# A change to a kernel

A Trainium2 kernel in Tile for eight cores. Each change is traced through the code before it is run; then its result is given, and at the end why.

## The inputs

From the reference program:

~~~python
D_MODEL = 1024
BATCH = 1
SEQ = 512
DEPTH = 2
HEAD_DIM = 64
N_DIFF = 4
DIFF_V = 2 * HEAD_DIM
N_FOX = 8
N_SB = 8
N_BRANCH = 3
D_FF = 2816
Q_BLOCK = 128
EPS = 1e-6
SUBLN_EPS = 1e-5
A_QK = N_DIFF * 2 * HEAD_DIM
W_A = N_DIFF * DIFF_V
W_B = N_FOX * HEAD_DIM
W_C = N_SB * HEAD_DIM
IN_SIZES = (A_QK, A_QK, W_A, W_B, W_B, W_B, N_FOX, W_C, W_C, W_C, N_BRANCH * D_MODEL)
N_IN = 9 * 512 + N_FOX + N_BRANCH * D_MODEL
kernel_name = "hybrid_diff_fox_stickbreak_macaron"
_drawn_inputs = setup_float32
def setup_float32(seed: int = 0) -> dict:
    key = jax.random.key(0)
    ks = jax.random.split(key, 24)
    f32 = jnp.float32
    def nrm(k, shape, fan_in):
        return jax.random.normal(k, shape, f32) * fan_in ** -0.5
    def gain(k, shape):
        return 1.0 + 0.05 * jax.random.normal(k, shape, f32)
    return {
        "x": jax.random.normal(ks[0], (BATCH, SEQ, D_MODEL), f32),
        "ffn1_norm": gain(ks[1], (DEPTH, D_MODEL)),
        "ffn1_w1": nrm(ks[2], (DEPTH, D_MODEL, D_FF), D_MODEL),
        "ffn1_w3": nrm(ks[3], (DEPTH, D_MODEL, D_FF), D_MODEL),
        "ffn1_w2": nrm(ks[4], (DEPTH, D_FF, D_MODEL), D_FF),
        "mix_norm": gain(ks[5], (DEPTH, D_MODEL)),
        "w_in": nrm(ks[6], (DEPTH, D_MODEL, N_IN), D_MODEL),
        "forget_bias": jax.random.uniform(ks[7], (DEPTH, N_FOX), f32, 1.0, 4.0),
        "diff_lq1": 0.1 * jax.random.normal(ks[8], (DEPTH, HEAD_DIM), f32),
        "diff_lk1": 0.1 * jax.random.normal(ks[9], (DEPTH, HEAD_DIM), f32),
        "diff_lq2": 0.1 * jax.random.normal(ks[10], (DEPTH, HEAD_DIM), f32),
        "diff_lk2": 0.1 * jax.random.normal(ks[11], (DEPTH, HEAD_DIM), f32),
        "diff_subln": gain(ks[12], (DEPTH, DIFF_V)),
        "proj_a": nrm(ks[13], (DEPTH, W_A, D_MODEL), W_A),
        "proj_b": nrm(ks[14], (DEPTH, W_B, D_MODEL), W_B),
        "proj_c": nrm(ks[15], (DEPTH, W_C, D_MODEL), W_C),
        "w_out": nrm(ks[16], (DEPTH, D_MODEL, D_MODEL), D_MODEL),
        "ffn2_norm": gain(ks[17], (DEPTH, D_MODEL)),
        "ffn2_w1": nrm(ks[18], (DEPTH, D_MODEL, D_FF), D_MODEL),
        "ffn2_w3": nrm(ks[19], (DEPTH, D_MODEL, D_FF), D_MODEL),
        "ffn2_w2": nrm(ks[20], (DEPTH, D_FF, D_MODEL), D_FF),
        "final_norm": gain(ks[21], (D_MODEL,)),
    }
def setup_float32(seed=0):
    import zlib
    import numpy as np
    out = dict(_drawn_inputs(seed))
    spreads = {}
    factors = {'diff_lq1': 3.531, 'diff_lk2': 3.203}
    for name, (base, spread) in spreads.items():
        noise = np.random.default_rng([zlib.crc32(name.encode()), seed]).standard_normal(out[name].shape)
        drawn = base * np.exp(spread * noise) if base else spread * noise
        out[name] = __import__('jax').numpy.asarray(drawn.astype(out[name].dtype))
    for name, factor in factors.items():
        out[name] = (out[name] * factor).astype(out[name].dtype)
    return out
def setup_inputs():
    return {k: jnp.asarray(v).astype(jnp.bfloat16) for k, v in setup_float32(0).items()}
~~~

## The kernel

This version passes the check below.

~~~python
import math
import concourse.bass as bass
from concourse import mybir
BF = mybir.dt.bfloat16
F32 = mybir.dt.float32
I32 = mybir.dt.int32
OP = mybir.AluOpType
AF = mybir.ActivationFunctionType
AX = mybir.AxisListType
G = [list(range(8))]
ALL8 = ("core_a", "core_b", "hbm")
NEG = -1.0e30
NCH = 4
P = 128
HS = 352
DEPTH = 2
SET_SILU = "silu_and_others"
SET_EXP = "natural_log_exp_and_others"
def input_shard_spec():
    spec = {}
    for f in ("ffn1", "ffn2"):
        spec[f + "_w1"] = (None, None, ALL8)
        spec[f + "_w3"] = (None, None, ALL8)
        spec[f + "_w2"] = (None, ALL8, None)
    for p in ("proj_a", "proj_b", "proj_c"):
        spec[p] = (None, None, ALL8)
    spec["w_out"] = (None, ALL8, None)
    return spec
class Step:
    def __init__(self, eng, dur, deps=(), after=None, lat=0.2, bank=None, n=0, tab=None):
        self.eng, self.dur, self.deps, self.after, self.lat = eng, dur, deps, after, lat
        self.bank, self.n, self.tab = bank, n, tab
class Planner:
    TABLE = 1.3
    KEEP = 2.0
    def __init__(self, banks, load_table):
        self.tab, self.load_table = None, load_table
        self.engine, self.events, self.threads = {}, {}, []
        self.banks = {k: [0.0] * n for k, n in banks.items()}
        self.held, self.now = {k: 0 for k in banks}, 0.0
    def add(self, prio, gen):
        step = next(gen, None)
        if step is not None:
            self.threads.append([prio, gen, step, 0.0])
    def start(self, th):
        step, ready = th[2], th[3]
        if step.after is not None:
            ready = max(step.after, default=0.0)
        for d in step.deps:
            if isinstance(d, float):
                ready = max(ready, d)
            elif d not in self.events:
                return None
            else:
                ready = max(ready, self.events[d])
        if step.n:
            avail = sorted(self.banks[step.bank])
            if len(avail) < step.n:
                return None
            ready = max(ready, avail[step.n - 1])
        t = max(ready, self.engine.get(step.eng, 0.0))
        return t + self.KEEP if step.tab and step.tab != self.tab else t
    def run(self):
        while self.threads:
            best = None
            for th in self.threads:
                t = self.start(th)
                if t is not None and (best is None or (t, th[0]) < best[0]):
                    best = ((t, th[0]), th)
            assert best is not None, "no step can be placed: %s" % [(th[0], th[2].eng, th[2].deps) for th in self.threads]
            (t, _), th = best
            step = th[2]
            if step.n:
                held = self.banks[step.bank]
                held.sort()
                del held[: step.n]
            if step.tab and step.tab != self.tab:
                self.load_table(step.tab)
                self.tab = step.tab
                t += self.TABLE - self.KEEP
            self.now = t
            self.engine[step.eng] = t + step.dur
            self.fin = th[3] = t + step.dur + step.lat
            try:
                th[2] = th[1].send(self.fin)
            except StopIteration:
                self.threads.remove(th)
class Kernel:
    def __init__(self, tc, ins, outs, pool, cpool, psum, pid):
        self.tc, self.nc, self.ins, self.outs = tc, tc.nc, ins, outs
        self.pool, self.cpool, self.psum = pool, cpool, psum
        self.pid = pid
        self.head = pid // 2
        self.half = pid % 2
    def free(self, bank, n=1):
        self.plan.banks[bank].extend([self.plan.fin] * n)
    def set(self, *key):
        self.plan.events[key] = self.plan.fin
    def bank(self, dtype=F32):
        return self.psum.tile([P, 512], dtype, tag="b", bufs=6, name="b")
    def small(self, n=128, dtype=F32):
        return self.psum.tile([P, n], dtype, tag="n", bufs=2, name="n")
    def load_x(self):
        nc, x = self.nc, self.ins["x"]
        xb = self.cpool.tile([P, NCH, P], BF, name="xb")
        flat = x[0].rearrange("(c r t) (b f) -> r (t b) c f", c=NCH, r=8, b=8)
        nc.sync.dma_start(out=xb[:], in_=flat[bass.ds(self.pid, 1)].rearrange("o p c f -> (o p) c f"))
        self.h = self.cpool.tile([P, NCH, P], F32, name="h")
        self.xb = xb
    def consts(self):
        nc, cp = self.nc, self.cpool
        self.ident = cp.tile([P, P], BF, name="ident")
        nc.gpsimd.memset(self.ident[:], 1.0)
        nc.gpsimd.affine_select(out=self.ident[:], in_=self.ident[:], compare_op=OP.is_equal, fill=0.0, base=0, pattern=[[-1, P]], channel_multiplier=1)
        self.bd = cp.tile([P, P], F32, name="bd")
        nc.gpsimd.memset(self.bd[:], 1.0 / 1024.0)
        v = self.bd[:].rearrange("p (t b) -> p t b", b=8)
        nc.gpsimd.affine_select(out=v, in_=v, compare_op=OP.is_ge, fill=0.0, base=0, pattern=[[-8, 16], [0, 8]], channel_multiplier=1)
        nc.gpsimd.affine_select(out=v, in_=v, compare_op=OP.is_ge, fill=0.0, base=7, pattern=[[8, 16], [0, 8]], channel_multiplier=-1)
        self.gm = {}
        self.load_gain("ffn1_norm")
    def load_gain(self, name):
        nc = self.nc
        src = self.ins[name]
        n = 2 if len(src.shape) == 2 else 1
        src = src[:, :] if n == 2 else src[:].unsqueeze(0)
        t = self.cpool.tile([P, n, P], BF, name=f"g_{name}")
        g = src.rearrange("l (b f) -> b l f", b=8)
        for l in range(n):
            nc.scalar.dma_start(out=t[:, l, :], in_=g[:, l, :].unsqueeze(0).broadcast_to([16, 8, P]))
            self.gm[name, l if n == 2 else None] = t[:, l, :]
    def consts2(self):
        nc, cp, ins = self.nc, self.cpool, self.ins
        gp = nc.gpsimd
        self.negtri = cp.tile([P, P], BF, name="negtri")
        gp.memset(self.negtri[:], -1.0)
        gp.affine_select(out=self.negtri[:], in_=self.negtri[:], compare_op=OP.is_ge, fill=0.0, base=0, pattern=[[-1, P]], channel_multiplier=1)
        self.negone = cp.tile([P, P], BF, name="negone")
        gp.memset(self.negone[:], -1.0)
        self.one = cp.tile([P, P], BF, name="one")
        gp.memset(self.one[:], 1.0)
        self.tri32 = cp.tile([P, P], F32, name="tri32")
        gp.memset(self.tri32[:], 1.0)
        gp.affine_select(out=self.tri32[:], in_=self.tri32[:], compare_op=OP.is_ge, fill=0.0, base=0, pattern=[[1, P]], channel_multiplier=-1)
        self.mqk = cp.tile([P, P], BF, name="mqk")
        gp.memset(self.mqk[:], 0.0)
        gp.affine_select(out=self.mqk[:], in_=self.mqk[:], compare_op=OP.is_ge, fill=NEG, base=0, pattern=[[-1, P]], channel_multiplier=1)
        self.mkq = cp.tile([P, P], BF, name="mkq")
        gp.memset(self.mkq[:], 0.0)
        gp.affine_select(out=self.mkq[:], in_=self.mkq[:], compare_op=OP.is_gt, fill=NEG, base=0, pattern=[[1, P]], channel_multiplier=-1)
        self.sel = cp.tile([P, 2, 64], BF, name="sel")
        for s in range(2):
            gp.tensor_copy(self.sel[:, s, :], self.ident[:, bass.ds(self.half * 64, 64)])
        slopes = cp.tile([P, 4], F32, name="slopes")
        for h in range(4):
            gp.memset(slopes[:, h : h + 1], 2.0 ** (-8.0 * (h + 1) / 4))
        self.slope = cp.tile([P, 1], F32, name="slope")
        gp.tensor_copy(self.slope[:], slopes[:, bass.ds(self.head, 1)])
        self.pos = cp.tile([P, 384], BF, name="pos")
        gp.memset(self.pos[:], 0.0)
        self.pf = cp.tile([P, 384], F32, name="pf")
        gp.iota(self.pf[:].rearrange("p (a b) -> p a b", a=3), pattern=[[128, 3], [0, 128]], base=-384, channel_multiplier=0, allow_small_or_imprecise_dtypes=True)
        self.pl = cp.tile([P, 384], F32, name="pl")
        gp.iota(self.pl[:].rearrange("p (a b) -> p a b", a=3), pattern=[[0, 3], [1, 128]], base=0, channel_multiplier=0, allow_small_or_imprecise_dtypes=True)
        self.eps_sub = cp.tile([P, 1], F32, name="eps_sub")
        gp.memset(self.eps_sub[:], 1e-5)
        self.qf, self.qs, self.qd = [], [], []
        for i in range(2):
            a = cp.tile([P, P], BF, name=f"qf{i}")
            gp.memset(a[64:128, :], 0.0)
            gp.memset(a[64:65, :], -1.0)
            gp.memset(a[96:97, :], -1.0)
            self.qf.append(a)
            b = cp.tile([P, P], BF, name=f"qs{i}")
            gp.memset(b[0:64, :], 0.0)
            self.qs.append(b)
            d = cp.tile([P, P], BF, name=f"qd{i}")
            gp.memset(d[0:64, 64:128], 0.0)
            gp.memset(d[64:128, 0:64], 0.0)
            self.qd.append(d)
        self.kf = cp.tile([P, 512], BF, name="kf")
        gp.memset(self.kf[64:128, :], 0.0)
        self.ks = cp.tile([P, 512], BF, name="ks")
        gp.memset(self.ks[0:64, :], 0.0)
        self.kd = cp.tile([P, 512], BF, name="kd")
        self.vd = cp.tile([P, NCH, P], BF, name="vd")
        self.vfs = cp.tile([P, NCH, P], BF, name="vfs")
    def consts3(self):
        nc, cp, ins = self.nc, self.cpool, self.ins
        gp = nc.gpsimd
        vec = {}
        for nm in ("diff_lq1", "diff_lk1", "diff_lq2", "diff_lk2"):
            vec[nm] = cp.tile([P, 2, 64], BF, name=nm)
            nc.scalar.dma_start(out=vec[nm][:].rearrange("p l f -> p (l f)"), in_=ins[nm][:, :].flatten().unsqueeze(0).broadcast_to([P, 128]))
        gb = cp.tile([P, 2], BF, name="subb")
        for l in range(DEPTH):
            nc.scalar.dma_start(out=gb[:, l : l + 1], in_=ins["diff_subln"][l : l + 1, :].rearrange("o d -> d o"))
        fb = cp.tile([P, 16], BF, name="fb")
        nc.scalar.dma_start(out=fb[:], in_=ins["forget_bias"][:, :].flatten().unsqueeze(0).broadcast_to([P, 16]))
        for nm in ("mix_norm", "ffn2_norm", "final_norm"):
            self.load_gain(nm)
        self.lamc, self.subg, self.fb = [], [], []
        self.eye64 = cp.tile([P, 64], BF, name="eye64")
        self.mdf = cp.tile([P, P], BF, name="mdf")
        yield Step("DVE", 0.1, after=[14.0])
        nc.vector.tensor_tensor(self.eye64[:], self.ident[:, 0:64], self.ident[:, 64:128], OP.add)
        yield Step("DVE", 0.7)
        nc.vector.tensor_scalar(self.pos[0:1, :], self.pf[0:1, :], self.slope[0:1, :], None, OP.mult)
        nc.vector.tensor_scalar(self.pos[32:33, :], self.pl[32:33, :], self.slope[32:33, :], None, OP.mult)
        yield Step("DVE", 0.3)
        nc.vector.scalar_tensor_tensor(self.mdf[:], self.pl[:, 0:128], self.slope[:], self.mqk[:], OP.mult, OP.add)
        pr = cp.tile([P, 2, 2, 64], F32, name="lamp")
        s = cp.tile([P, 4], F32, name="lams")
        yield Step("DVE", 0.8)
        nc.vector.tensor_tensor(pr[:, :, 0, :], vec["diff_lq1"][:], vec["diff_lk1"][:], OP.mult)
        nc.vector.tensor_tensor(pr[:, :, 1, :], vec["diff_lq2"][:], vec["diff_lk2"][:], OP.mult)
        nc.vector.reduce_sum(s[:], pr[:].rearrange("p l i f -> p (l i) f"), axis=AX.X)
        for l in range(DEPTH):
            lam_init = 0.8 - 0.6 * math.exp(-0.3 * l)
            g = cp.tile([P, 1], F32, name=f"subg{l}")
            nc.vector.tensor_scalar(g[:], gb[:, l : l + 1], 1.0 - lam_init, None, OP.mult)
            self.subg.append(g)
            f32b = cp.tile([P, 1], F32, name=f"fbo{l}")
            gp.tensor_copy(f32b[:], fb[:, bass.ds(self.pid + l * 8, 1)])
            self.fb.append(f32b)
            w = cp.tile([P, 1], F32, name=f"lamc{l}")
            gp.memset(w[0:64, :], 1.0)
            self.lamc.append(w)
        e = cp.tile([P, 4], F32, name="lame")
        yield Step("ACT", 0.1, deps=[("mix", 0, 0)], tab=SET_EXP)
        nc.scalar.activation(e[:], s[:], AF.Exp)
        yield Step("DVE", 0.2)
        for l in range(DEPTH):
            lam_init = 0.8 - 0.6 * math.exp(-0.3 * l)
            nc.vector.scalar_tensor_tensor(self.lamc[l][64:128, :], e[64:128, 2 * l + 1 : 2 * l + 2], -lam_init, e[64:128, 2 * l : 2 * l + 1], OP.add, OP.subtract)
        self.set("consts")
    def ffn_loads(self, name, l):
        nc, cp, ins = self.nc, self.cpool, self.ins
        slot = {("ffn1", 0): 0, ("ffn2", 0): 1, ("ffn1", 1): 2, ("ffn2", 1): 0}[name, l]
        if slot not in self.wset:
            w1 = cp.tile([P, 8, 384], BF, name=f"w1_{slot}")
            w3 = cp.tile([P, 8, 384], BF, name=f"w3_{slot}")
            w2 = cp.tile([P, 3, 1024], BF, name=f"w2_{slot}")
            for t in (w1, w3):
                nc.vector.memset(t[:, :, HS:384], 0.0)
            nc.vector.memset(w2[96:128, 2, :], 0.0)
            self.wset[slot] = (w1, w3, w2)
        w1, w3, w2 = self.wset[slot]
        s2 = ins[name + "_w2"][l]
        out = []
        for t, nm in ((w1, "_w1"), (w3, "_w3")):
            src = ins[name + nm][l].rearrange("(k p) n -> p k n", p=P)
            for q in range(4):
                out.append((0.55, t[:, 2 * q : 2 * q + 2, 0:HS], src[:, 2 * q : 2 * q + 2, :]))
        for m in range(2):
            out.append((0.8, w2[:, m, :], s2[m * P : m * P + P, :]))
        out.append((0.6, w2[0:96, 2, :], s2[256:352, :]))
        return (w1, w3, w2), out
    def mix_loads(self, l):
        nc, cp, ins = self.nc, self.cpool, self.ins
        w = cp.tile([P, 8, 1160], BF, name=f"win{l}")
        src = ins["w_in"][l].rearrange("(k p) n -> p k n", p=P)
        out = []
        def ld(dst, n, base, idx, step):
            for q in range(0, 8, 4):
                out.append((n / 176, w[:, q : q + 4, dst : dst + n], src[:, q : q + 4, bass.ds(idx * step + base, n)]))
        ld(384, 64, 2048, self.pid, 64)
        ld(448, 64, 3592, self.pid, 64)
        ld(256, 64, 1536, self.pid, 64)
        ld(320, 64, 3080, self.pid, 64)
        ld(128, 128, 512, self.head, 128)
        ld(0, 128, 0, self.head, 128)
        ld(896, 128, 1024, self.head, 128)
        ld(1024, 64, 2560, self.pid, 64)
        ld(1088, 64, 4104, self.pid, 64)
        out.append((0.45, w[:, :, 1152:1160], src[:, :, 3072:3080]))
        for g in range(3):
            ld(512 + g * 128, 128, 4616 + g * 1024, self.pid, 128)
        pa = cp.tile([P, 4, P], BF, name=f"pa{l}")
        out.append((0.73, pa[:], ins["proj_a"][l].rearrange("(h p) n -> p h n", p=P)))
        pb = cp.tile([P, 8, P], BF, name=f"pb{l}")
        self.pads.append(pb[64:128])
        out.append((0.73, pb[0:64], ins["proj_b"][l].rearrange("(h p) n -> p h n", p=64)))
        pc = cp.tile([P, 8, P], BF, name=f"pc{l}")
        self.pads.append(pc[0:64])
        out.append((0.73, pc[64:128], ins["proj_c"][l].rearrange("(h p) n -> p h n", p=64)))
        wo = cp.tile([P, 1024], BF, name=f"wo{l}")
        out.append((0.8, wo[:], ins["w_out"][l]))
        return (w, pa, pb, pc, wo), out
    def loader(self):
        slot = 11.0
        for gap, deps, key, loads in self.loads:
            for dur, dst, src in loads:
                yield Step("SP", 0.05, after=[slot], deps=deps)
                slot = max(slot, self.plan.now) + dur * gap
                ins = self.nc.sync.dma_start(out=dst, in_=src)
                if self.last_pe is not None:
                    info = mybir.DependencyInfo(mybir.DependencyClass.Sync, mybir.DependencyReason.DATA)
                    self.tc.add_manual_dep(ins.ins, self.last_pe.ins.name, info, reason="load pacing")
            self.plan.events[("w",) + key] = self.plan.now + 2.0
    def mm(self, *args, **kw):
        self.last_pe = self.nc.tensor.matmul(*args, **kw)
    def allgather(self, dst, src, c):
        with self.tc.collective(replica_groups=G, shared_outs=[dst], sems=1, stream=f"c{c}") as cc:
            inc = cc.remote_dma_broadcast_einops(dst, src, remote_sem=cc.sems[0], repeat="R p f -> S p R f")
            cc.wait_inc(cc.sems[0], inc, acquire=[dst])
    def reduce_scatter(self, dst, src, c):
        with self.tc.collective(replica_groups=G, shared_outs=[dst], shared_ins=[src], sems=1, stream=f"c{c}") as cc:
            inc = cc.remote_dma_broadcast_einops(dst, src, remote_sem=cc.sems[0], reduce="R (S t) (b f) -> S (t b) f", op=OP.add, sizes={"b": 8})
            cc.wait_inc(cc.sems[0], inc, acquire=[dst], acquire_for_writing=[src])
    def rsqrt(self, ps, n):
        nc, pool = self.nc, self.pool
        v = lambda nm: pool.tile([P, n], F32, tag=nm, bufs=4, name=nm)
        x, y, t, a, b, r = (v(nm) for nm in ("nx", "ny", "nt", "na", "nb", "nr"))
        yield Step("DVE", 0.07)
        nc.vector.tensor_scalar(x[:], ps[:], 1e-6, None, OP.add)
        self.free("n")
        yield Step("DVE", 0.07, lat=0.12)
        nc.vector.tensor_scalar(y[:].bitcast(I32), x[:].bitcast(I32), -0.5, 1597463007.0, OP.mult, OP.add)
        yield Step("DVE", 0.19, lat=0.12)
        if n == 1:
            nc.vector.tensor_scalar(t[:], y[:], y[:], x[:], OP.mult, OP.mult)
        else:
            nc.vector.tensor_tensor(t[:], y[:], y[:], OP.mult)
            nc.vector.tensor_tensor(t[:], t[:], x[:], OP.mult)
        yield Step("DVE", 0.07, lat=0.12)
        nc.vector.tensor_scalar(a[:], t[:], -5.0 / 16, 21.0 / 16, OP.mult, OP.add)
        yield Step("DVE", 0.13, lat=0.12)
        if n == 1:
            nc.vector.tensor_scalar(b[:], a[:], t[:], -35.0 / 16, OP.mult, OP.add)
        else:
            nc.vector.tensor_tensor(b[:], a[:], t[:], OP.mult)
            nc.vector.tensor_scalar(b[:], b[:], -35.0 / 16, None, OP.add)
        yield Step("DVE", 0.13, lat=0.12)
        if n == 1:
            nc.vector.tensor_scalar(r[:], b[:], t[:], 35.0 / 16, OP.mult, OP.add)
        else:
            nc.vector.tensor_tensor(r[:], b[:], t[:], OP.mult)
            nc.vector.tensor_scalar(r[:], r[:], 35.0 / 16, None, OP.add)
        return y, r
    def norm(self, c, gain):
        nc, pool = self.nc, self.pool
        h = self.h[:, c, :]
        f0 = self.plan.fin
        sq = pool.tile([P, P], F32, tag="sq", bufs=2, name="sq")
        ss = pool.tile([P, 1], F32, tag="ss", bufs=4, name="ss")
        f1 = yield Step("ACT", 0.3)
        nc.scalar.activation(sq[:], h, AF.Square, accum_out=ss[:])
        hg = pool.tile([P, P], F32, tag="hg", bufs=4, name="hg")
        yield Step("DVE", 0.2, after=[f0])
        nc.vector.tensor_tensor(hg[:], h, gain, OP.mult)
        yield Step("PE", 0.1, after=[f1], lat=0.3, bank="n", n=1)
        ps = self.small(1)
        self.mm(ps[:], self.bd[:], ss[:], start=True, stop=True)
        y, r = yield from self.rsqrt(ps, 1)
        u = pool.tile([P, P], BF, tag="un", bufs=3, name="un")
        yield Step("DVE", 0.26)
        nc.vector.tensor_scalar(u[:], hg[:], y[:], r[:], OP.mult, OP.mult)
        return u
    def first_norm(self):
        nc, pool = self.nc, self.pool
        gain = self.gm["ffn1_norm", 0]
        sq = pool.tile([P, P], F32, tag="sq", bufs=2, name="sq")
        ss = pool.tile([P, NCH], F32, tag="ss0", bufs=1, name="ss0")
        hg = pool.tile([P, NCH, P], F32, tag="hg0", bufs=1, name="hg0")
        yield Step("ACT", 1.3, after=[3.0])
        for c in range(NCH):
            nc.scalar.activation(sq[:], self.xb[:, c, :], AF.Square, accum_out=ss[:, c : c + 1])
        yield Step("DVE", 0.8, after=[3.0])
        for c in range(NCH):
            nc.vector.tensor_tensor(hg[:, c, :], self.xb[:, c, :], gain, OP.mult)
        yield Step("PE", 0.1, lat=0.3, bank="n", n=1)
        ps = self.small(NCH)
        nc.tensor.matmul(ps[:], self.bd[:], ss[:], start=True, stop=True)
        y, r = yield from self.rsqrt(ps, NCH)
        m = pool.tile([P, NCH, P], BF, tag="um0", bufs=1, name="um0")
        u = pool.tile([P, NCH, P], BF, tag="u0", bufs=1, name="u0")
        for lo, n in ((0, 1), (1, 3)):
            yield Step("DVE", 0.26 * n)
            for c in range(lo, lo + n):
                nc.vector.tensor_scalar(u[:, c, :], hg[:, c, :], y[:, c : c + 1], r[:, c : c + 1], OP.mult, OP.mult)
            yield Step("PE", 0.1 * n, bank="b", n=1)
            ps = self.bank(BF)
            for c in range(n):
                nc.tensor.transpose(ps[:, c * P : c * P + P], u[:, lo + c, :], self.ident[:])
            yield Step("DVE", 0.1 * n)
            nc.vector.tensor_copy(m[:, lo : lo + n, :].rearrange("p c f -> p (c f)"), ps[:, 0 : n * P])
            self.free("b")
            yield Step("POOL", 0.8, lat=1.8 + 0.7 * (n - 1))
            uT = pool.tile([P, 8, n, P], BF, tag=f"uTa{lo}", bufs=1, name=f"uTa{lo}")
            self.allgather(uT[:].rearrange("p r c f -> p r (c f)"), m[:, lo : lo + n, :].rearrange("p c f -> p (c f)"), lo)
            for c in range(n):
                self.uT["ffn1", 0, lo + c] = uT[:, :, c, :].rearrange("p r (t b) -> p r t b", b=8)
                self.set("ffn1", 0, lo + c)
        yield Step("DVE", 0.4)
        nc.vector.tensor_copy(self.h[:], self.xb[:])
        yield Step("POOL", 4.0)
        for t in self.pads:
            nc.gpsimd.memset(t, 0.0)
    def spread(self, c, u, key):
        nc, pool = self.nc, self.pool
        yield Step("PE", 0.1, bank="n", n=1)
        ps = self.small(P, BF)
        nc.tensor.transpose(ps[:], u[:], self.ident[:])
        m = pool.tile([P, P], BF, tag="um", bufs=4, name="um")
        yield Step("DVE", 0.15)
        nc.vector.tensor_copy(m[:], ps[:])
        self.free("n")
        yield Step("POOL", 0.8, lat=1.8)
        uT = pool.tile([P, 8, P], BF, tag=f"uT{c}", bufs=1, name=f"uT{c}")
        self.allgather(uT[:], m[:], c)
        self.uT[(*key, c)] = uT[:].rearrange("p r (t b) -> p (r t) b", b=8)
        self.set(*key, c)
    def partial_out(self, c, mm, d, coef):
        nc, pool = self.nc, self.pool
        y = pool.tile([P, 1024], BF, tag=f"y{c}", bufs=1, name=f"y{c}")
        fin = []
        for n in range(2):
            f = yield Step("PE", d, after=fin[-1:] and [self.plan.fin - 0.2] or None, bank="b", n=1)
            ps = self.bank()
            mm(ps, slice(n * 512, n * 512 + 512))
            pe = f
            if n == 0:
                g = yield Step("DVE", 0.6)
                nc.vector.tensor_copy(y[:, 0:512], ps[:])
            else:
                g = yield Step("ACT", 0.5)
                nc.scalar.copy(y[:, 512:1024], ps[:])
            self.free("b")
            fin.append(g)
            self.plan.fin = pe
        yield Step("POOL", 0.8, after=fin, lat=2.6)
        rs = pool.tile([P, P], BF, tag=f"rs{c}", bufs=1, name=f"rs{c}")
        self.reduce_scatter(rs[:], y[:], c)
        yield Step("DVE", 0.2)
        nc.vector.scalar_tensor_tensor(self.h[:, c, :], rs[:], coef, self.h[:, c, :], OP.mult, OP.add)
    def handover(self, c, gain, l, key):
        u = yield from self.norm(c, self.gm[gain, l])
        if key is not None:
            yield from self.spread(c, u, key)
            return
        yield Step("POOL", 0.8, lat=1.8)
        every = self.pool.tile([P, 8, P], BF, tag=f"uT{c}", bufs=1, name=f"fin{c}")
        self.allgather(every[:], u[:], c)
        dst = self.outs[0][0].rearrange("(c r t) (b f) -> c (t b) r f", c=NCH, r=8, b=8)
        yield Step("SP", 0.1)
        self.nc.sync.dma_start(out=dst[c], in_=every[:])
    def ffn(self, key, l, c, nxt):
        nc, pool = self.nc, self.pool
        w1, w3, w2 = self.W[key, l]
        yield Step("PE", 1.6, deps=[(key, l, c), ("w", key, l)], bank="b", n=1)
        uT = self.uT[key, l, c]
        col = (lambda k: uT[:, :, :, k]) if len(uT.shape) == 4 else (lambda k: uT[:, :, k])
        pa = self.bank()
        for m in range(3):
            for k in range(8):
                self.mm(pa[:, m * P : m * P + P], w1[:, k, m * P : m * P + P], col(k), start=(k == 0), stop=(k == 7))
        f0 = self.plan.fin
        f1 = yield Step("PE", 1.6, after=[f0 - 0.2], bank="b", n=1)
        pb = self.bank()
        for m in range(3):
            for k in range(8):
                self.mm(pb[:, m * P : m * P + P], w3[:, k, m * P : m * P + P], col(k), start=(k == 0), stop=(k == 7))
        sa = pool.tile([P, 384], BF, tag="sa", bufs=2, name="sa")
        f2 = yield Step("ACT", 0.4, after=[f0], tab=SET_SILU)
        nc.scalar.activation(sa[:], pa[:, 0:384], AF.Silu)
        self.free("b")
        hid = pool.tile([P, 3, P], BF, tag="hid", bufs=2, name="hid")
        yield Step("DVE", 0.5, after=[f1, f2])
        nc.vector.tensor_tensor(hid[:].rearrange("p m t -> p (m t)"), sa[:], pb[:, 0:384], OP.mult)
        self.free("b")
        def mm(ps, cols):
            for m in range(3):
                self.mm(ps[:], hid[:, m, :], w2[:, m, cols], start=(m == 0), stop=(m == 2))
        yield from self.partial_out(c, mm, 0.8, 0.5)
        yield from self.handover(c, *nxt)
    def qkv(self, c, l):
        nc, pool = self.nc, self.pool
        w = self.W["mix", l][0]
        kc = slice(c * P, c * P + P)
        par = c % 2
        def proj(ps, cols, rhs):
            for k in range(8):
                self.mm(ps, w[:, k, cols], rhs(k), start=(k == 0), stop=(k == 7))
        deps = [("mix", l, c), ("w", "mix", l)]
        if c >= 2:
            deps.append(("qdone", l, c - 2))
        if l:
            deps.extend(("att", l - 1, k) for k in range(NCH))
        f = yield Step("PE", 1.1, deps=deps, bank="b", n=1)
        uT = self.uT["mix", l, c]
        full = lambda k: uT[:, :, k]
        own = lambda k: uT[:, bass.ds(self.half * 64, 64), k]
        b1 = self.bank()
        proj(b1[:, 0:128], slice(384, 512), full)
        proj(b1[:, 128:256], slice(256, 384), full)
        pe = f - 0.2
        e1 = yield Step("ACT", 0.4, after=[f])
        nc.scalar.copy(self.kf[0:64, kc], b1[0:64, 0:128])
        nc.scalar.mul(self.qf[par][0:64, :], b1[0:64, 128:256], 0.125)
        e2 = yield Step("DVE", 0.45, after=[f])
        nc.vector.tensor_copy(self.ks[64:128, kc], b1[64:128, 0:128])
        nc.vector.tensor_scalar(self.qs[par][64:128, :], b1[64:128, 128:256], 0.125, None, OP.mult)
        self.plan.fin = max(e1, e2)
        self.free("b")
        self.set("qs", l, c)
        f = yield Step("PE", 1.05, after=[pe], bank="b", n=1)
        pe = f - 0.2
        b3 = self.bank()
        for k in range(8):
            self.mm(b3[:, 0:264], uT[:, :, k], w[:, k, 896:1160], start=(k == 0), stop=(k == 7))
        t = lambda nm, n=1: pool.tile([P, n], F32, tag=nm, bufs=2, name=nm)
        fx, fa, fe, fl, fm, lf = t("fx"), t("fa"), t("fe"), t("fl"), t("fm"), t("lf", P)
        g = yield Step("DVE", 0.35, after=[f])
        nc.vector.tensor_scalar(fx[:], b3[:, bass.ds(self.pid + 256, 1)], self.fb[l][:], None, OP.add)
        nc.vector.tensor_scalar(fa[:], fx[:], -1.0, fx[:], OP.mult, OP.min)
        g = yield Step("ACT", 0.25, tab=SET_EXP)
        nc.scalar.activation(fe[:], fa[:], AF.Exp)
        nc.scalar.activation(fl[:], fe[:], AF.Ln, bias=1.0)
        v1 = yield Step("ACT", 0.2, after=[f])
        nc.scalar.copy(self.vd[:, c, :], b3[:, 0:128])
        v2 = yield Step("DVE", 0.2, after=[f])
        nc.vector.tensor_copy(self.vfs[:, c, :], b3[:, 128:256])
        self.plan.fin = max(v1, v2)
        self.free("b")
        self.set("v", l, c)
        f = yield Step("PE", 0.8, after=[pe], bank="b", n=1)
        b2 = self.bank()
        proj(b2[:, 0:128], slice(128, 256), full)
        proj(b2[:, 128:192], slice(0, 128), own)
        e2 = yield Step("DVE", 0.3, after=[g])
        nc.vector.tensor_scalar(fm[:], fx[:], 0.0, fl[:], OP.min, OP.subtract)
        nc.vector.tensor_copy(lf[:], fm[:].broadcast_to([P, P]))
        e4 = yield Step("DVE", 0.2, after=[f])
        nc.vector.tensor_copy(self.kd[:, kc], b2[:, 0:128])
        e3 = yield Step("ACT", 0.25, after=[f])
        nc.scalar.mul(self.qd[par][0:64, 0:64], b2[0:64, 128:192], 0.125)
        nc.scalar.mul(self.qd[par][64:128, 64:128], b2[64:128, 128:192], 0.125)
        self.plan.fin = max(e3, e4)
        self.free("b")
        self.set("qd", l, c)
        deps = [("carry", l, c - 1)] if c else []
        yield Step("PE", 0.3, after=[e2], deps=deps, bank="n", n=1)
        cs = self.small(P)
        self.mm(cs[:], lf[:], self.tri32[:], start=True, stop=True)
        cc = pool.tile([P, P], F32, tag="cc", bufs=3, name="cc")
        ch = pool.tile([P, P], BF, tag="ch", bufs=2, name="ch")
        yield Step("DVE", 0.25)
        if c == 0:
            nc.vector.tensor_copy(cc[64:128, :], cs[64:128, :])
        else:
            nc.vector.tensor_scalar(cc[64:128, :], cs[64:128, :], self.carry[64:128, 127:128], None, OP.add)
        self.carry = cc
        self.free("n")
        self.set("carry", l, c)
        yield Step("DVE", 0.15)
        nc.vector.tensor_copy(ch[64:128, :], cc[64:128, :])
        yield Step("DVE", 0.3)
        nc.vector.tensor_copy(self.kf[64:65, kc], ch[64:65, :])
        nc.vector.tensor_tensor(self.kf[96:97, kc], cc[96:97, :], ch[96:97, :], OP.subtract)
        self.set("qf", l, c)
    def gates(self, c, l):
        nc, pool = self.nc, self.pool
        w = self.W["mix", l][0]
        yield Step("PE", 1.6, deps=[("mix", l, c), ("qd", l, c)], bank="b", n=1)
        uT = self.uT["mix", l, c]
        ps = self.bank()
        for g in range(3):
            for k in range(8):
                self.mm(ps[:, g * P : g * P + P], w[:, k, 512 + g * P : 640 + g * P], uT[:, :, k], start=(k == 0), stop=(k == 7))
        raw = pool.tile([P, 384], F32, tag=f"gr{c}", bufs=1, name=f"gr{c}")
        yield Step("ACT", 0.45, tab=SET_EXP)
        nc.scalar.activation(raw[:], ps[:, 0:384], AF.Exp, scale=-1.0)
        self.free("b")
        yield Step("ACT", 0.45, tab=SET_EXP)
        nc.scalar.activation(raw[:], raw[:], AF.Ln, bias=1.0)
        yield Step("ACT", 0.45, tab=SET_EXP)
        nc.scalar.activation(raw[:], raw[:], AF.Exp, scale=-1.0)
        self.gt[c] = raw
        self.set("gate", l, c)
    def stick(self, c, l):
        nc, pool = self.nc, self.pool
        n, par, W = c + 1, c % 2, c * P + P
        kc = slice(c * P, W)
        f = yield Step("PE", 0.066 * (n + 1), deps=[("qs", l, c)], bank="b", n=1)
        z = self.bank()
        for b in range(n):
            self.mm(z[:, b * P : b * P + P], self.ks[:, b * P : b * P + P], self.qs[par][:], start=(b == 0), stop=(b != c), skip_group_check=True)
        self.mm(z[:, kc], self.ident[:], self.mkq[:], start=False, stop=True, skip_group_check=True)
        az = pool.tile([P, 512], F32, tag="az", bufs=2, name="az")
        d = 0.1 + W / 1200
        yield Step("ACT", d)
        nc.scalar.activation(az[:, 0:W], z[:, 0:W], AF.Abs)
        yield Step("ACT", d + 0.05, tab=SET_EXP)
        nc.scalar.activation(az[:, 0:W], az[:, 0:W], AF.Exp, scale=-1.0)
        yield Step("ACT", d + 0.05, tab=SET_EXP)
        nc.scalar.activation(az[:, 0:W], az[:, 0:W], AF.Ln, bias=1.0)
        sp = pool.tile([P, 512], BF, tag="sp", bufs=2, name="sp")
        yield Step("DVE", 0.07 + W / 960)
        nc.vector.scalar_tensor_tensor(sp[:, 0:W], z[:, 0:W], 0.0, az[:, 0:W], OP.max, OP.add)
        yield Step("PE", 0.066 * (n * (n + 1) // 2))
        for b in range(n):
            self.mm(z[:, b * P : b * P + P], self.negtri[:], sp[:, b * P : b * P + P], start=False, stop=(b == c), skip_group_check=True)
            for b2 in range(b + 1, n):
                self.mm(z[:, b * P : b * P + P], self.negone[:], sp[:, b2 * P : b2 * P + P], start=False, stop=(b2 == c), skip_group_check=True)
        wst = pool.tile([P, 512], BF, tag="wst", bufs=2, name="wst")
        yield Step("ACT", d, tab=SET_EXP)
        nc.scalar.activation(wst[:, 0:W], z[:, 0:W], AF.Exp)
        yield Step("PE", 0.066 * n, deps=[("v", l, c)])
        for b in range(n):
            self.mm(z[:, 0:128], self.vfs[:, b, :], wst[:, b * P : b * P + P], start=(b == 0), stop=(b == c))
        yield Step("DVE", 0.2, deps=[("oT", l, c)])
        nc.vector.tensor_copy(self.oT[c][64:128, 64:192], z[64:128, 0:128])
        self.free("b")
        self.set("o3", l, c)
    def soft(self, s, nm, W):
        nc, pool = self.nc, self.pool
        t = lambda nm, n_=1, dt=F32: pool.tile([P, n_], dt, tag=nm, bufs=2, name=nm)
        mx, p, sm, rs = t("mx" + nm), t("p" + nm, 512, BF), t("sm" + nm), t("ri" + nm)
        yield Step("DVE", 0.07 + W / 960)
        nc.vector.tensor_reduce(mx[:], s[:, 0:W], axis=AX.X, op=OP.max, negate=True)
        yield Step("ACT", 0.25 + W / 1200, tab=SET_EXP)
        nc.scalar.activation(p[:, 0:W], s[:, 0:W], AF.Exp, bias=mx[:], accum_out=sm[:])
        yield Step("DVE", 0.08)
        nc.vector.reciprocal(rs[:], sm[:])
        return p, rs
    def fox(self, c, l):
        nc, pool = self.nc, self.pool
        n, par, W = c + 1, c % 2, c * P + P
        kc = slice(c * P, W)
        yield Step("PE", 0.066 * (n + 1), deps=[("qf", l, c)], bank="b", n=1)
        sf = self.bank()
        self.mm(sf[:, 0:W], self.qf[par][:], self.kf[:, 0:W], start=True, stop=False)
        self.mm(sf[:, kc], self.ident[:], self.mqk[:], start=False, stop=True)
        pf, rf = yield from self.soft(sf, "f", W)
        df = pool.tile([P, P], BF, tag="df", bufs=2, name="df")
        yield Step("DVE", 0.15)
        nc.vector.tensor_scalar(df[:], self.ident[:], rf[:], None, OP.mult)
        yield Step("PE", 0.066 * n)
        for b in range(n):
            self.mm(sf[:, b * P : b * P + P], pf[:, b * P : b * P + P], df[:], start=True, stop=True)
        pft = pool.tile([P, 512], BF, tag="pft", bufs=2, name="pft")
        yield Step("DVE", 0.07 + W / 960)
        nc.vector.tensor_copy(pft[:, 0:W], sf[:, 0:W])
        yield Step("PE", 0.066 * n, deps=[("v", l, c)])
        for b in range(n):
            self.mm(sf[:, 0:128], self.vfs[:, b, :], pft[:, b * P : b * P + P], start=(b == 0), stop=(b == c))
        yield Step("DVE", 0.2, deps=[("oT", l, c)])
        nc.vector.tensor_copy(self.oT[c][0:64, 64:192], sf[0:64, 0:128])
        self.free("b")
        self.set("o2", l, c)
    def diff(self, c, l):
        nc, pool = self.nc, self.pool
        n, par, W = c + 1, c % 2, c * P + P
        kc = slice(c * P, W)
        t = lambda nm, n_=1, dt=F32: pool.tile([P, n_], dt, tag=nm, bufs=2, name=nm)
        yield Step("PE", 0.066 * (2 * n), deps=[("qd", l, c), ("consts",)], bank="b", n=1)
        self.oT[c] = pool.tile([P, 192], BF, tag=f"oT{c}", bufs=1, name=f"oT{c}")
        self.set("oT", l, c)
        sd = self.bank()
        self.mm(sd[:, 0:W], self.qd[par][:], self.kd[:, 0:W], start=True, stop=False)
        if c:
            self.mm(sd[:, 0 : c * P], self.one[:], self.pos[:, 384 - c * P : 384], start=False, stop=False)
        self.mm(sd[:, kc], self.sel[:].rearrange("p s i -> p (s i)"), self.mdf[:], start=False, stop=True)
        pd, rd = yield from self.soft(sd, "d", W)
        dd = t("dd", 64, BF)
        yield Step("DVE", 0.2)
        nc.vector.tensor_scalar(dd[:], self.eye64[:], rd[:], self.lamc[l][:], OP.mult, OP.mult)
        yield Step("PE", 0.033 * n)
        for b in range(n):
            self.mm(sd[:, b * 64 : b * 64 + 64], pd[:, b * P : b * P + P], dd[:], start=True, stop=True)
        pdt = t("pdt", 256, BF)
        yield Step("DVE", 0.07 + n / 15)
        nc.vector.tensor_copy(pdt[:, 0 : n * 64], sd[:, 0 : n * 64])
        yield Step("PE", 0.033 * n, deps=[("v", l, c)])
        od = sd[:, 256:320]
        for b in range(n):
            self.mm(od, self.vd[:, b, :], pdt[:, b * 64 : b * 64 + 64], start=(b == 0), stop=(b == c))
        sq = t("osq", 64, BF)
        yield Step("ACT", 0.15)
        nc.scalar.activation(sq[:], od, AF.Square)
        yield Step("PE", 0.05, bank="n", n=1)
        ms = self.small(64)
        self.mm(ms[:], self.one[:], sq[:], start=True, stop=True)
        ln, rs = t("oln", 64), t("ors", 64)
        yield Step("ACT", 0.3, tab=SET_EXP)
        nc.scalar.activation(ln[:], ms[:], AF.Ln, scale=1.0 / 128, bias=self.eps_sub[:])
        nc.scalar.activation(rs[:], ln[:], AF.Exp, scale=-0.5)
        self.free("n")
        yield Step("DVE", 0.2)
        nc.vector.scalar_tensor_tensor(self.oT[c][:, 0:64], od, self.subg[l][:], rs[:], OP.mult, OP.mult)
        self.free("b")
        self.set("o1", l, c)
    def mix_out(self, c, l):
        nc, pool = self.nc, self.pool
        w, pa, pb, pc, wo = self.W["mix", l]
        yield Step("POOL", 0.8, deps=[("o1", l, c), ("o2", l, c), ("o3", l, c)], lat=2.0)
        self.set("att", l, c)
        self.set("qdone", l, c)
        self.plan.events["att", l, c] = self.plan.now
        self.plan.events["qdone", l, c] = self.plan.now
        oA = pool.tile([P, 8, 192], BF, tag=f"oA{c}", bufs=1, name=f"oA{c}")
        self.allgather(oA[:], self.oT[c][:], c)
        yield Step("PE", 1.35, bank="b", n=1)
        ps = self.bank()
        for e in range(2):
            for h in range(4):
                self.mm(ps[:, e * 64 : e * 64 + 64], pa[:, h, :], oA[:, 2 * h + e, 0:64], start=(h == 0), stop=(h == 3))
        for r in range(8):
            self.mm(ps[:, 128:256], pb[:, r, :], oA[:, r, 64:192], start=(r == 0), stop=(r == 7))
        for r in range(8):
            self.mm(ps[:, 256:384], pc[:, r, :], oA[:, r, 64:192], start=(r == 0), stop=(r == 7))
        g = pool.tile([P, 384], F32, tag="gm", bufs=2, name="gm")
        yield Step("DVE", 0.5, deps=[("gate", l, c)])
        nc.vector.tensor_tensor(g[:], self.gt[c][:], ps[:, 0:384], OP.mult)
        self.free("b")
        s = pool.tile([P, P], F32, tag="gs", bufs=2, name="gs")
        yield Step("DVE", 0.2)
        nc.vector.tensor_tensor(s[:], g[:, 0:128], g[:, 128:256], OP.add)
        m = pool.tile([P, P], BF, tag="mT", bufs=2, name="mT")
        yield Step("DVE", 0.2)
        nc.vector.tensor_tensor(m[:], s[:], g[:, 256:384], OP.add)
        def mm(ps2, cols):
            self.mm(ps2[:], m[:], wo[:, cols], start=True, stop=True)
        yield from self.partial_out(c, mm, 0.27, 1.0)
        yield from self.handover(c, "ffn2_norm", l, ("ffn2", l))
    def run(self):
        nc = self.nc
        self.last_pe = None
        self.plan = Planner({"b": 6, "n": 2}, self.nc.scalar.preload_act_table_set)
        self.uT, self.W, self.wset, self.gt, self.oT = {}, {}, {}, [None] * NCH, [None] * NCH
        self.loads = []
        def queue(gap, deps, key, got):
            self.W[key], loads = got
            self.loads.append((gap, deps, key, loads))
        self.pads = []
        first, second = [("mix", 0, 3)], [("mix", 1, 3)]
        queue(1.0, [], ("ffn1", 0), self.ffn_loads("ffn1", 0))
        queue(1.1, [], ("mix", 0), self.mix_loads(0))
        queue(1.3, first, ("ffn2", 0), self.ffn_loads("ffn2", 0))
        queue(1.3, first, ("ffn1", 1), self.ffn_loads("ffn1", 1))
        queue(1.3, first, ("mix", 1), self.mix_loads(1))
        queue(1.5, second, ("ffn2", 1), self.ffn_loads("ffn2", 1))
        ET = mybir.EngineType
        with self.tc.manual_schedule(engines={ET.PE, ET.DVE, ET.Activation, ET.Pool, ET.SP}):
            self.load_x()
            self.consts()
            for _, dst, src in self.loads.pop(0)[3]:
                nc.sync.dma_start(out=dst, in_=src)
            self.plan.events["w", "ffn1", 0] = 8.0
            self.consts2()
            add = self.plan.add
            add((0,), self.first_norm())
            self.plan.run()
            add((9,), self.loader())
            add((5,), self.consts3())
            for l in range(DEPTH):
                for c in range(NCH):
                    s = l * 10
                    add((s + 1, c), self.ffn("ffn1", l, c, ("mix_norm", l, ("mix", l))))
                    add((s + 2, c, 1), self.qkv(c, l))
                    add((s + 2, c, 0, 0), self.diff(c, l))
                    add((s + 2, c, 0, 1), self.stick(c, l))
                    add((s + 2, c, 0, 2), self.fox(c, l))
                    add((s + 3, c, 0), self.gates(c, l))
                    add((s + 3, c, 1), self.mix_out(c, l))
                    last = ("ffn1_norm", l + 1, ("ffn1", l + 1)) if l + 1 < DEPTH else ("final_norm", None, None)
                    add((s + 4, c), self.ffn("ffn2", l, c, last))
            self.plan.run()
def kernel(tc, ins, outs):
    nc = tc.nc
    pid = nc.partition_id()
    with tc.sbuf_pool(name="work", bufs=2) as pool, tc.sbuf_pool(name="const", bufs=1) as cpool, tc.psum_pool(name="ps", bufs=1) as psum:
        Kernel(tc, ins, outs, pool, cpool, psum, pid).run()
~~~

## The check

Each version is built for the chip and then run in the instruction-level simulator with its race detector on. The run must end, and the outputs must be finite and agree with the reference within bounds. A version can fail by a data race, a semaphore race, a deadlock, NaN or inf, wrong values, a read of memory that it has not written, or a refusal by the build. The simulator fills memory that was never written with NaN and refuses most reads of bytes that still belong to an earlier tile. Tile gives a tile its slot at its first write; tiles of one tag take their slots in the order in which the code first writes them, while other ready work may be reordered; a deadlock over slots is found when the kernel is built.

## Change 1, to the kernel above

~~~diff
--- before.py
+++ after.py
@@ -274,6 +274,7 @@
         ld(1024, 64, 2560, self.pid, 64)
         ld(1088, 64, 4104, self.pid, 64)
         out.append((0.45, w[:, :, 1152:1160], src[:, :, 3072:3080]))
+        qkv, out = out, []
         for g in range(3):
             ld(512 + g * 128, 128, 4616 + g * 1024, self.pid, 128)
         pa = cp.tile([P, 4, P], BF, name=f"pa{l}")
@@ -286,7 +287,7 @@
         out.append((0.73, pc[64:128], ins["proj_c"][l].rearrange("(h p) n -> p h n", p=64)))
         wo = cp.tile([P, 1024], BF, name=f"wo{l}")
         out.append((0.8, wo[:], ins["w_out"][l]))
-        return (w, pa, pb, pc, wo), out
+        return (w, pa, pb, pc, wo), qkv, out
     def loader(self):
         slot = 11.0
         for gap, deps, key, loads in self.loads:
@@ -406,7 +407,7 @@
         yield Step("DVE", 0.15)
         nc.vector.tensor_copy(m[:], ps[:])
         self.free("n")
-        yield Step("POOL", 0.8, lat=1.8)
+        yield Step("POOL", 1.2, lat=1.5)
         uT = pool.tile([P, 8, P], BF, tag=f"uT{c}", bufs=1, name=f"uT{c}")
         self.allgather(uT[:], m[:], c)
         self.uT[(*key, c)] = uT[:].rearrange("p r (t b) -> p (r t) b", b=8)
@@ -429,7 +430,7 @@
             self.free("b")
             fin.append(g)
             self.plan.fin = pe
-        yield Step("POOL", 0.8, after=fin, lat=2.6)
+        yield Step("POOL", 1.3, after=fin, lat=2.2)
         rs = pool.tile([P, P], BF, tag=f"rs{c}", bufs=1, name=f"rs{c}")
         self.reduce_scatter(rs[:], y[:], c)
         yield Step("DVE", 0.2)
@@ -439,7 +440,7 @@
         if key is not None:
             yield from self.spread(c, u, key)
             return
-        yield Step("POOL", 0.8, lat=1.8)
+        yield Step("POOL", 1.2, lat=1.5)
         every = self.pool.tile([P, 8, P], BF, tag=f"uT{c}", bufs=1, name=f"fin{c}")
         self.allgather(every[:], u[:], c)
         dst = self.outs[0][0].rearrange("(c r t) (b f) -> c (t b) r f", c=NCH, r=8, b=8)
@@ -562,7 +563,7 @@
     def gates(self, c, l):
         nc, pool = self.nc, self.pool
         w = self.W["mix", l][0]
-        yield Step("PE", 1.6, deps=[("mix", l, c), ("qd", l, c)], bank="b", n=1)
+        yield Step("PE", 1.6, deps=[("mix", l, c), ("qd", l, c), ("w", "gate", l)], bank="b", n=1)
         uT = self.uT["mix", l, c]
         ps = self.bank()
         for g in range(3):
@@ -701,7 +702,7 @@
         self.plan.events["qdone", l, c] = self.plan.now
         oA = pool.tile([P, 8, 192], BF, tag=f"oA{c}", bufs=1, name=f"oA{c}")
         self.allgather(oA[:], self.oT[c][:], c)
-        yield Step("PE", 1.35, bank="b", n=1)
+        yield Step("PE", 1.35, deps=[("w", "gate", l)], bank="b", n=1)
         ps = self.bank()
         for e in range(2):
             for h in range(4):
@@ -736,10 +737,13 @@
         self.pads = []
         first, second = [("mix", 0, 3)], [("mix", 1, 3)]
         queue(1.0, [], ("ffn1", 0), self.ffn_loads("ffn1", 0))
-        queue(1.1, [], ("mix", 0), self.mix_loads(0))
-        queue(1.3, first, ("ffn2", 0), self.ffn_loads("ffn2", 0))
-        queue(1.3, first, ("ffn1", 1), self.ffn_loads("ffn1", 1))
-        queue(1.3, first, ("mix", 1), self.mix_loads(1))
+        mix = [self.mix_loads(l) for l in range(DEPTH)]
+        queue(1.05, [], ("mix", 0), mix[0][:2])
+        queue(1.15, first, ("gate", 0), mix[0][::2])
+        queue(1.2, first, ("ffn2", 0), self.ffn_loads("ffn2", 0))
+        queue(1.4, first, ("ffn1", 1), self.ffn_loads("ffn1", 1))
+        queue(1.6, first, ("mix", 1), mix[1][:2])
+        queue(2.0, first, ("gate", 1), mix[1][::2])
         queue(1.5, second, ("ffn2", 1), self.ffn_loads("ffn2", 1))
         ET = mybir.EngineType
         with self.tc.manual_schedule(engines={ET.PE, ET.DVE, ET.Activation, ET.Pool, ET.SP}):
~~~

### Trace

1. The diff in order:
   - `mix_loads`: `qkv, out = out, []` after the `w[:, :, 1152:1160]` load. It splits the list of DMA descriptions and adds no tile. The return becomes a triple.
   - `spread`, `partial_out`, `handover`: the POOL `Step` durations and latencies change (1.2/1.5, 1.3/2.2, 1.2/1.5). They touch only planner times, and through them the emission order.
   - `gates`: new dep `("w", "gate", l)` on a PE step with one bank of tag `b`.
   - `mix_out`: the same dep on the PE step of 1.35.
   - `run`: both `mix_loads` calls come first; the queues become `("mix", 0)`, `("gate", 0)`, ffn2, ffn1, `("mix", 1)`, `("gate", 1)`, ffn2. Gaps change, and gate 0 waits for `first`.

2. Does `ld` still append to the old list after the rebinding? `ld` is a closure that reads `out` from the enclosing scope at each call. `out` is rebound in `mix_loads` itself, so the later `ld(512 + g * 128, ...)` calls append to the new list. `qkv` keeps nine `ld` calls of two pieces each plus the forget columns: 19 entries. The new `out` holds 6 gate pieces, pa, pb, pc and wo: 10 entries. Nothing is lost or doubled.

3. Do the slices give the pair that `self.W[key], loads = got` unpacks? `mix[0][:2]` is (tiles, qkv), and `mix[0][::2]` takes items 0 and 2, which are (tiles, out). Both have length two. `W["mix", l]` is still the five-tile tuple that `qkv`, `gates` and `mix_out` read. `self.loads.pop(0)` still removes `("ffn1", 0)`, which is queued first.

4. Who writes the bytes `qkv` reads under `("w", "mix", l)`? It reads columns 384:512, 256:384, 896:1160, 128:256 and 0:128. The kept loads write 384, 448, 256, 320 (64 each), 128 and 0 (128 each), 896 (128), 1024 and 1088 (64 each), and 1152:1160. The union is 0:512 and 896:1160, exactly the columns read. The hole 512:896 is read only by `gates`, at `512 + g * P` for g = 0, 1, 2, ending at 896.

5. Can `gates` or `mix_out` read before the second list is emitted? The loader sets `self.plan.events[("w",) + key]` after the last DMA of that key. With key `("gate", 0)` the event is `("w", "gate", 0)`, the very name in the new deps. `start` returns None while the name is missing. In `mix_out`, pa, pb and pc are read in the step that carries the dep, and `wo` is read later in the same generator. Every read is therefore emitted after its write, and Tile orders the reads behind the DMA completions. The zeroed halves `pb[64:128]` and `pc[0:64]` come from `self.pads`, which is reset before the two calls and consumed in `first_norm`, so all four pads are filled. This closes the never-written question.

6. The gate DMA into `w` is now issued after some `qkv` matmuls on the same tile. Is this a race? The DMA writes columns 512:896 while the PE reads 0:512 or 896:1160, so the bytes are disjoint. If Tile tracked the tile more coarsely, it would only add a wait on matmuls already emitted. The loader's manual dependency also points at `self.last_pe`, an earlier matmul. No edge points forward in the emission order. The DMAs that together fill the tile write disjoint columns or k rows, so their lack of mutual order does no harm.

7. Could the planner stall? The loader is one thread: gate 0 waits for `("mix", 0, 3)`. That event comes from ffn1 chunk 3's `spread`, which needs only ffn1 weights and its collectives. Then ffn2 0, ffn1 1, mix 1 and gate 1 follow on `first`. The last set waits for `("mix", 1, 3)`, which needs ffn1 1 and layer 0's outputs; ffn2 0 and gate 0 are loaded before. `qkv` for chunk 2 needs `("qdone", l, 0)`; that event is set in `mix_out` before its PE step, so it does not wait for gate weights. No cycle exists.

8. Can banks run out with holders waiting? Gate steps and `mix_out` steps become ready later than before. A `mix_out` bank is held until `("gate", l, c)`. Its gate thread has priority (s+3, c, 0) against (s+3, c, 1) and is ready no later, so it takes its bank first. Gate banks then free after one ACT step. Attention threads hold a bank while waiting for `("v", l, c)` or `("oT", l, c)`. At most two chunks are in attention because of `qdone` of c - 2, and `diff` has a better priority than `stick` and `fox` at equal times. Among the attention and `mix_out` threads, six holders all waiting would need two `mix_out` banks ahead of their gates, which this order excludes; the `ffn` threads, which hold one bank while they wait for a second, are not counted here.

9. Does the changed order break a two-slot tag? The attention tags `az`, `sp`, `wst`, `lf` and the `soft` tiles are limited to two chunks by `qdone`. The tags `gm`, `gs` and `mT` are not, and four chunks can now pile up behind gate 0. Taking PE starts of 0, 1.35, 2.7 and 4.05 for four ready `mix_out` steps: `gm` 0 is written near 1.55, and its `gs` read is ready 0.2 after it ends, and wins ties by chunk. `m` 0 is ready near 3.0. At 4.05 its two 0.27 matmul steps tie with the fourth 1.35 step and win, while `m` 2 comes later than 5. The third write thus follows the first tile's last read. This is an estimate from the planner's numbers, not a full replay, so some risk stays.

10. Do the new POOL times touch the collectives? Each chunk keeps its stream `c{c}`, and tags `uT{c}`, `y{c}`, `rs{c}`, `oA{c}` have one slot per chunk, used serially inside a chunk's dependency chain. The `uT{c}` read by `gates` is replaced only by the ffn2 `spread`, which follows `mix_out` and therefore the gate event. All cores trace the same order, since `pid` enters only as an offset. `un` (3 slots) and `um` (4) are read soon after writing by the PE or POOL step of the same thread.

11. Space and operands: no tile is added, and no engine or shape changes. Values keep their arithmetic.

12. No fault follows from the printed lines. The riskiest new access is the gate and projection weight read after the split load; it closes with `deps=[("w", "gate", l)]` and the event name built in `loader`. What remains is a slot order upset by the new timing, which the estimate in step 9 does not show. The forecast is a pass.

Verdict before the run: it passes the check (chance of passing: 86 in 100).

### Result

The version passed the check.

## Why change 1 passed

A near version read memory that it had not written, or went out of bounds:

~~~text
concourse.bass_interp.WorkerFailure: Worker process crashed during simulation: 1 (exit code 1), 2 (exit code 1), 3 (exit code 1), 4 (exit code 1), 5 (exit code 1), 6 (exit code 1), 7 (exit code 1), 8 (exit code 1)
Worker 1 raised RuntimeError: Attempt to read data for sbuf tensor pc0_119 (id: 12) accessed memory that's partially uninitialized
(The other workers' errors are in this exception's `raised`, and on stderr.)
~~~

From that version to this one:

~~~diff
--- before.py
+++ after.py
@@ -703,5 +703,5 @@
         oA = pool.tile([P, 8, 192], BF, tag=f"oA{c}", bufs=1, name=f"oA{c}")
         self.allgather(oA[:], self.oT[c][:], c)
-        yield Step("PE", 1.35, bank="b", n=1)
+        yield Step("PE", 1.35, deps=[("w", "gate", l)], bank="b", n=1)
         ps = self.bank()
         for e in range(2):
~~~

The riskiest access is `mix_out`'s read of `pa`, `pb`, `pc` and `wo`. The split moves their loads into a second list that `queue(1.15, first, ("gate", 0), mix[0][::2])` holds back until `("mix", 0, 3)`. The event `("w", "mix", 0)`, which `qkv` waits for, now says nothing about them.

The line that keeps it right is `yield Step("PE", 1.35, deps=[("w", "gate", l)], bank="b", n=1)`. The loader sets that event only after emitting the last DMA of the list, and `start` returns None while the name is missing. Every read is therefore written into the program after its load, and Tile orders the two.

The rule comes from the code and the message: a read emitted before its load has no writer to wait for.

The near version differs only by that dep. Its run failed on `pc0_119`, "partially uninitialized". `pc[0:64]` is zeroed through `self.pads`, so the missing half is likely `pc[64:128]`, whose load had not been emitted. `pa` and `pb` are read earlier in the same step without a complaint, so the step likely fell between the loads of `pb` and `pc`. The later dep `("gate", l, c)` stands on the DVE step, after these matmuls.

`gates` is covered by its own `("w", "gate", l)`.

On a chip. No chip run of this version is shown, and a pass in the simulator leaves that open.

The trace in hindsight. The forecast was right. Step 5 decided it: it matched the event name set in `loader` with the new deps, and followed `pa`, `pb`, `pc` and `wo` to the step that carries the dep. The near run confirms that choice of riskiest access.

One claim in step 9 is false: the two 0.27 matmul steps do not both go ahead of the fourth 1.35 step. After the first one, ending near 4.32, `partial_out` yields `Step("DVE", 0.6)`, which cannot start before that end plus the 0.2 latency. The planner therefore places the fourth 1.35 step at 4.32, and the second matmul, the last read of `m` 0, only near 5.67. The margin before the write of `m` 2 is thinner than the step suggests. The other steps hold, step 8 for the threads that it counts.

Step 9 was an estimate from planner times, as it said; steps 8 and 10 reasoned about bank and slot order without a replay. The pass settles those doubts for this emission order in the simulator: no bank or slot deadlock, and no upset of `gm`, `gs` or `mT`.

When one load list is split under two event keys, list every tile, or the columns of a tile, in the delayed part and check that each step reading those bytes waits for the new key before its first read of them, not only a later step of the same generator.
